# A change to a kernel

A Trainium2 kernel in Tile. Each change is traced through the code before it is run; then its result is given, and at the end why.

## The inputs

From the reference program:

~~~python
D_MODEL = 1024
BATCH = 1
SEQ = 512
DEPTH = 1
POOL_WINDOWS = (2, 4, 8, 16)
POOL_GROUPS = len(POOL_WINDOWS)
POOL_GROUP_DIM = D_MODEL // 16
POOL_WIDTH = POOL_GROUPS * POOL_GROUP_DIM
ATTN_PATTERNS = ((128, 1), (512, 4), (2048, 16))
N_ATTN_GROUPS = len(ATTN_PATTERNS)
HEAD_DIM = 64
HEADS_PER_GROUP = 4
N_ATTN_HEADS = N_ATTN_GROUPS * HEADS_PER_GROUP
ATTN_WIDTH = N_ATTN_HEADS * HEAD_DIM
ATTN_OUT_WIDTH = HEADS_PER_GROUP * HEAD_DIM
ROPE_THETA = 10000.0
BLOCK = 128
N_BRANCHES = 2
IN_WIDTH = POOL_WIDTH + 3 * ATTN_WIDTH + N_BRANCHES * D_MODEL
D_FF = ((8 * D_MODEL // 3 + 255) // 256) * 256
N_MOD = 9
EPS = 1e-6
kernel_name = "hybrid_pool_dilated_attn_macaron_block"
_drawn_inputs = setup_inputs
def setup_inputs(seed: int = 0) -> dict:
    key = jax.random.key(seed)
    ks = jax.random.split(key, 20)
    f32 = jnp.float32
    def lin(k, shape, fan_in, scale=1.0):
        return jax.random.normal(k, shape, f32) * (scale * fan_in ** -0.5)
    def gain(k, shape):
        return 1.0 + 0.05 * jax.random.normal(k, shape, f32)
    x = jax.random.normal(ks[0], (BATCH, SEQ, D_MODEL), f32)
    c = jax.random.normal(ks[1], (BATCH, D_MODEL), f32)
    offset = jax.random.randint(ks[2], (BATCH, 1), 0, 1024, dtype=jnp.int32)
    positions = (jnp.arange(SEQ, dtype=jnp.int32)[None, :] + offset).astype(jnp.int32)
    return {
        "x": x,
        "c": c,
        "positions": positions,
        "w_ada": lin(ks[3], (DEPTH, D_MODEL, N_MOD * D_MODEL), D_MODEL, 0.5),
        "b_ada": 0.02 * jax.random.normal(ks[4], (DEPTH, N_MOD * D_MODEL), f32),
        "g_norm_ffn1": gain(ks[5], (DEPTH, D_MODEL)),
        "w_ffn1_in": lin(ks[6], (DEPTH, D_MODEL, 2 * D_FF), D_MODEL),
        "w_ffn1_out": lin(ks[7], (DEPTH, D_FF, D_MODEL), D_FF),
        "g_norm_mix": gain(ks[8], (DEPTH, D_MODEL)),
        "w_in": lin(ks[9], (DEPTH, D_MODEL, IN_WIDTH), D_MODEL),
        "w_pool": lin(ks[10], (DEPTH, POOL_GROUPS, POOL_GROUP_DIM, POOL_GROUP_DIM), POOL_GROUP_DIM),
        "pool_scale": 1.0 + 0.1 * jax.random.normal(ks[11], (DEPTH, POOL_WIDTH), f32),
        "w_pool_branch": lin(ks[12], (DEPTH, POOL_WIDTH, D_MODEL), POOL_WIDTH),
        "w_attn_branch": lin(ks[13], (DEPTH, ATTN_OUT_WIDTH, D_MODEL), ATTN_OUT_WIDTH),
        "w_out": lin(ks[14], (DEPTH, D_MODEL, D_MODEL), D_MODEL),
        "g_norm_ffn2": gain(ks[15], (DEPTH, D_MODEL)),
        "w_ffn2_in": lin(ks[16], (DEPTH, D_MODEL, 2 * D_FF), D_MODEL),
        "w_ffn2_out": lin(ks[17], (DEPTH, D_FF, D_MODEL), D_FF),
        "g_final": gain(ks[18], (D_MODEL,)),
    }
def setup_inputs(seed=0):
    import zlib
    import numpy as np
    out = dict(_drawn_inputs(seed))
    spreads = {}
    factors = {'b_ada': 3.467,
     'g_norm_ffn1': 6.783,
     'g_norm_mix': 6.995,
     'pool_scale': 3.797,
     'g_norm_ffn2': 7.656}
    for name, (base, spread) in spreads.items():
        noise = np.random.default_rng([zlib.crc32(name.encode()), seed]).standard_normal(out[name].shape)
        drawn = base * np.exp(spread * noise) if base else spread * noise
        out[name] = __import__('jax').numpy.asarray(drawn.astype(out[name].dtype))
    for name, factor in factors.items():
        out[name] = (out[name] * factor).astype(out[name].dtype)
    return out
~~~

## The kernel

This version passes the check below. Parts that the changes do not touch are left out, as marked.

~~~python
from contextlib import ExitStack
import numpy as np
import concourse.bass as bass
import concourse.tile as tile
from concourse import mybir
F32 = mybir.dt.float32
F32R = mybir.dt.float32r
I32 = mybir.dt.int32
AF = mybir.ActivationFunctionType
OP = mybir.AluOpType
P = 128
T = 512
HT = 256
D = 1024
# ... lines 15 to 23 left out
TWO_PI = 2.0 * np.pi
def _cw_parts():
    parts, rest = [], TWO_PI
    for bits in (8, 8, 8):
        e = int(np.floor(np.log2(rest)))
        s = 2.0 ** (bits - 1 - e)
        c = np.floor(rest * s) / s
        parts.append(float(np.float32(c)))
        rest -= c
    parts.append(float(np.float32(rest)))
# ... lines 34 to 39 left out
def _blocks(w, c0, c1, j):
    rows = (w[:D // 2], w[D // 2:])
# ... lines 42 to 47 left out
def lay_ffn(w_in, w_out, first, plain, block_parts):
# ... lines 49 to 58 left out
    for part, (k0, k1) in enumerate(PARTS):
# ... lines 60 to 62 left out
        tiles = [_fmajor(w_out[k0 * P:k1 * P], np.arange(m * P, (m + 1) * P)) for m in range(KT)]
# ... lines 64 to 68 left out
def lay_mix(w_in, w_pb, w_ab, w_out):
    ch = []
    w_pb = w_pb[POOLED]
    def qk(g):
        for base in (256, 1024):
            for hp in (0, 1):
                ch.append(_fmajor(w_in, base + (4 * g + 2 * hp) * 64 + np.arange(P)))
# ... lines 76 to 93 left out
    for m in range(KT):
        ch.append(_fmajor(w_out, np.arange(m * P, (m + 1) * P)))
    return ch
FIRST = 4
RING = 6 * 1024 + 512 + 128
SHIFT = 16
# ... lines 100 to 106 stand in the diff
def pairs_before(n, part):
    k1 = PARTS[part][1]
    return k1 if part + 1 == len(PARTS) else k1 + 2
def chunk_widths():
    outs = [D] * (KT // 2 * (len(PARTS) - 1)) + [(FT - PARTS[-1][0]) * P] * KT
    f1 = [2 * FIRST * P] * KT + [D] * (2 * (FT - FIRST)), outs
    mix = [D] * 24 + [4 * P] * 2 + ([D] * 4 + [4 * P] * 2) * (KT // 2 - 1) + [D] * KT
    return f1, mix, ([D] * (2 * FT), outs)
class Kernel:
# ... lines 116 to 118 left out
    def plan(self):
# ... lines 120 to 136 left out
        def blocks(recs, plus=False):
# ... lines 138 to 147 left out
            for need, src, make in ((0, r11, None), (1, x0, (x0, r12, r11, add)), (2, x1, (x1, r22, x0, add)), (3, r21, None),
                                    (3, r12, (r12, r22, r12, not plus and add)), (3, r22, None),
                                    (3, x2, (x2, r21, x1, not plus and add))):
                for j, x in enumerate((r11, r12, r22, r21)):
                    if x == src or (make and x in make):
                        self.last[n + j] = len(self.order)
                self.order.append((D, n + need, src, make))
        def shift(i):
            self.shifted.update(range(len(self.order) - i, len(self.order)))
        def ffn(n, ins, outs, first):
# ... lines 158 to 161 left out
            for part, (k0, k1) in enumerate(PARTS):
                while j < pairs_before(n, part):
# ... lines 164 to 171 left out
                if part in BLOCK_PARTS[n]:
# ... lines 173 to 190 left out
        self.pos, self.held, self.retired, self.half = 0, None, [], None
        self.small, self.smalls = None, []
        self.at, self.start, self.top = {}, {}, 0
# ... lines 194 to 196 left out
    def fetch(self, n=None):
        n = len(self.order) - 1 if n is None else min(n, len(self.order) - 1)
        while self.fetched <= self.order[n][1]:
            i = self.fetched
            name, off, w = self.loads[i]
            free = self.small if self.small is not None and w <= T else self.free
# ... lines 203 to 229 left out
        w, u, at, pieces = self.order[i][0], self.unit(i), self.top, []
# ... lines 231 to 247 left out
    def split_hi(self):
        held = max(self.pos - 1, 0) if self.held is None else self.held
# ... lines 250 to 255 left out
        if got is None:
            assert i >= self.pos, "no room"
            return False
        self.start[i] = self.top
        self.at[i], self.top = got
        self.fetch(i)
        assert self.fetched > self.order[i][1], "no buffer"
# ... lines 263 to 270 left out
        for y, x in parts:
            self.nc.scalar.activation(self.hi[:, y], r[:, x], AF.Copy)
# ... lines 273 to 276 left out
    def split_lo(self):
# ... lines 278 to 286 left out
        for n in [n for n in self.buf if self.last[n] == i]:
            b = self.buf.pop(n)
            if not any(b is x for x in self.retired):
                (self.small if any(b is x for x in self.smalls) else self.free).append(b)
    def look(self, ahead=3):
        if self.held is not None:
# ... lines 293 to 295 left out
    def take(self):
        i = self.pos
        self.split(i)
        assert self.done > i
# ... lines 300 to 312 left out
    def nb(self):
        b = self.banks[self.bi % len(self.banks)]
        self.bi += 1
        return b
    def ada_fetch(self, j, n=1):
        t = self.ada_free.pop(0) if self.ada_free is not None else self.adaw.tile([P, D], F32, name="ada")
        for c in np.split(np.arange(D), n):
            c = slice(c[0], c[-1] + 1)
            self.nc.sync.dma_start(t[:, c], self.a["wada"][j * P:(j + 1) * P, c])
        self.adat[j] = t
    def ada_do(self, j, n=1):
        t, mod = self.adat.pop(j), self.mod[:, j:j + 1]
        for i in range(n):
            c = slice(i * D // n, (i + 1) * D // n)
            o = self.part if i else mod
            self.nc.vector.scalar_tensor_tensor(t[:, c], t[:, c], 1.0, self.cond[:, c], op0=OP.mult, op1=OP.mult,
# ... lines 329 to 341 left out
    def bg(self):
# ... lines 343 to 400 left out
    def norm_u(self, n, k, hs, t, rest=True):
# ... lines 402 to 433 left out
    def out_tail(self, ms, ksrc, gate, nxt, squares):
        nc = self.nc
        tiles, starts, put, rest = {}, {}, [], self.spare()
        A, Bh = slice(0, HT), slice(HT, T)
        step = None
        self.held = self.pos
        for h, hs in enumerate((A, Bh)):
            for m in ms:
# ... lines 442 to 453 left out
                for i, (hi, lo, uh, ul) in enumerate(ks):
                    if h == 1 and m == ms[1] and i == 3:
                        self.stats_t(rest[0], A)
                    if h == 1 and m == ms[2] and i == 1:
                        self.spread(rest[0], A)
# ... lines 459 to 474 left out
    def out_end(self, ms, ksrc, gate):
        nc = self.nc
        v, g = nc.vector, nc.gpsimd
        tiles = {}
        A, Bh = slice(0, HT), slice(HT, T)
        rA, rB = self.spare()
        self.held = self.pos
        def scaled(m, hs):
            nc.scalar.activation(self.O[m][:, hs], self.H[m][:, hs], AF.Copy, scale=self.g(3)[:, m:m + 1])
        def final(e, m, hs, r):
            o = self.O[m][:, hs]
            e.tensor_tensor(o, o, r[:, hs], op=OP.mult)
        def store(m0, m1, hs, queue):
            queue.dma_start(self.out[m0 * P:m1 * P, hs].rearrange("(m p) t -> p m t", p=P), self.OO[:, m0:m1, hs])
        for h, hs in enumerate((A, Bh)):
            for m in ms:
# ... lines 491 to 499 left out
                for i, (hi, lo, uh, ul) in enumerate(tiles[m]):
                    if h and m == ms[1] and i == n // 2:
                        self.stats_t(rA, A)
                    if h and m == ms[2] and i == n // 2:
                        self.spread(rA, A)
                        nc.scalar.activation(self.R[:, A], rA[:, A], AF.Copy)
# ... lines 506 to 526 left out
        def warm(n):
            for _ in range(n):
# ... lines 529 to 535 left out
        nc.scalar.activation(self.R[:, Bh], rC[:, Bh], AF.Copy)
        for e, j, queue in ((v, 0, nc.sync), (v, 3, nc.scalar), (v, 4, nc.sync), (v, 5, nc.scalar), (g, 1, nc.sync),
                            (v, 6, nc.scalar), (v, 7, nc.sync), (g, 2, nc.scalar)):
            final(e, j, Bh, self.R if e is g else rB)
            store(j, j + 1, Bh, queue)
    def head(self, n, banks, table, between=()):
        nc = self.nc
        A, Bh = slice(0, HT), slice(HT, T)
        self.held = self.pos
        stepA, stepB = self.stepA, self.norm_steps(n, Bh)
        w = [self.take() for _ in banks]
        both, late = list(range(4)), (0, 1, 2)
        steps = [(k, late) for k in range(4)] + [(k, (3,)) for k in range(4)] + [(k, both) for k in range(4, KT)]
        for h, hs in enumerate((A, Bh)):
            for i, (k, which) in enumerate(steps if h == 0 else [(k, both) for k in range(KT)]):
# ... lines 551 to 561 left out
                for j in which:
                    self.mm3(banks[j][:, hs], *w[j][k], self.UH[k][:, hs], self.UL[k][:, hs], k == 0, k == KT - 1)
# ... lines 564 to 570 left out
        self.held = None
    def work(self, name, w):
        return self.wk[name][:, :w]
    def ffn_post(self, j, s, pb):
# ... lines 575 to 577 left out
        nc.vector.tensor_tensor(h, s, pb, op=OP.mult)
# ... lines 579 to 581 left out
        nc.scalar.activation(hh, h, AF.Copy)
# ... lines 583 to 601 left out
    def u_steps(self, n):
# ... lines 603 to 606 left out
        def split(i, u):
            x = u if i < 3 else u.rearrange("p (k t) -> p k t", k=4)
            parts = [lambda: nc.scalar.activation(self.S[i][0], x, AF.Copy),
# ... lines 610 to 615 left out
        def minus(o, x, y):
            return lambda: v.scalar_tensor_tensor(o, x, -1.0, y, op0=OP.mult, op1=OP.subtract)
# ... lines 618 to 625 left out
    def later(self, n, f):
        self.put.append((self.now + n, f))
# ... lines 628 to 639 left out
    def duo(self, n, j, first, last, extra):
        nc, v = self.nc, self.nc.vector
        copy = lambda o, x, f=1.0: nc.scalar.activation(o, x, AF.Copy, scale=f)
        early = first is not None
# ... lines 644 to 651 left out
        A, B, C = self.nb(), self.nb(), self.nb()
# ... lines 653 to 656 left out
        silu = lambda h, bank: nc.scalar.activation(q(s)[:, :, h, :], r(bank), AF.Silu)
        def mult():
            v.tensor_tensor(c, s, c, op=OP.mult)
        def high():
            copy(self.HHall[:, j % NH * T:(j % NH + 2) * T], c)
        def low():
            x = slice(j % NH * T, (j % NH + 2) * T)
# ... lines 664 to 670 stand in the diff
            if i == 6:
                v.tensor_tensor(q(c)[:, :, 1, :], r(u3), r(p5), op=OP.subtract)
            late = i == 2 and n == 0 and j == PLAIN[0]
            if not late:
                self.look(3 if early and i < 4 else 4)
            self.product(bank, u, start, 0 if i else extra)
            self.step()
            if n == 0 and i in ROWS.get(j, ()):
                self.bg()
            if i == 0:
                copy(C, A)
                if first:
                    first()
                    self.free += self.rawx[:1]
            elif i == 1:
                copy(p5, B)
            elif i == 2:
# ... lines 688 to 699 stand in the diff
        if last:
            mult()
            high()
            low()
        elif then:
# ... lines 705 to 713 stand in the diff
            self.later(2, low)
    def block_hidden(self, j):
        nc, v = self.nc, self.nc.vector
        at = lambda i, n=1: self.wide[:, i * HT:(i + n) * HT]
        two, one = slice(j % NH * T, (j % NH + 2) * T), slice(j // 2 % 2 * 3 * HT, (j // 2 % 2 + 1) * 3 * HT)
        sub = lambda o, x, y: lambda: v.tensor_tensor(at(o), at(x), at(y), op=OP.subtract)
        minus = lambda o, x, y: lambda: v.scalar_tensor_tensor(at(o), at(x), -1.0, at(y), op0=OP.mult, op1=OP.subtract)
        high = lambda o, x: lambda: nc.scalar.activation(o, x, AF.Copy)
# ... lines 722 to 725 left out
    def out_blocks(self, n, k0):
        nc, v, M = self.nc, self.nc.vector, self.nc.tensor.matmul
        gate = self.mod[:, 24 * n + 16:24 * n + 24]
        copy = lambda o, x: nc.scalar.activation(o, x, AF.Copy)
        r = lambda x: x.rearrange("p (m t) -> p m t", m=2)
        x = self.banks[self.bi % 6:] + self.banks[:self.bi % 6]
        spare = [b for b in self.B if not any(b is y for y in x)]
        A, B, C, U = x[:2], [x[2], spare[0]], [x[5], x[3]], [spare[1], x[4]]
        self.banks, self.bi = C + B + A, 0
# ... lines 735 to 745 left out
        def gated(m, h, x):
            y = self.H[m] if h is None else self.H[m][:, h * HT:(h + 1) * HT]
            v.scalar_tensor_tensor(y, x, (gate if m < 4 else self.minus)[:, m % 4 if m > 3 else m:m % 4 + 1], y,
                                   op0=OP.mult, op1=OP.add)
        def lower(banks, h):
            return lambda: [gated(m, h, banks[m // 2][:, m % 2 * HT:(m % 2 + 1) * HT]) for m in range(4)]
        def sums(h, banks):
            for i in range(2):
                y = ev[:, 2 * i:2 * i + 2, h, :]
                v.tensor_tensor(y, y, r(banks[i]), op=OP.add)
        for i, (banks, u, start) in enumerate(((A, 6, True), (B, 5, True), (A, 4, False), (C, 1, False), (A, 3, False),
# ... lines 757 to 759 left out
            for m in range(4):
                o = banks[m // 2][:, m % 2 * HT:(m % 2 + 1) * HT]
# ... lines 762 to 769 left out
            for y in range(2):
                if i == 0:
                    copy(C[y], A[y])
                elif i == 1:
                    copy(ev[:, 2 * y:2 * y + 2, 1, :], r(B[y]))
                elif i == 2:
                    copy(ev[:, 2 * y:2 * y + 2, 0, :], r(A[y]))
                elif i == 4:
                    copy(U[y], A[y])
            if i == 4:
                lower(C, 0)()
            elif i == 5:
                sums(1, U)
            elif i == 6:
# ... lines 784 to 786 left out
                self.later(1, lower(A, 1))
    def ffn2(self):
        self.put, self.now = [], 0
        self.negate(2)
        bk = [self.nb() for _ in range(4)]
        adds, (s2, s1, s0, last) = self.u_steps(2)
        self.head(2, bk, AF.Silu, adds[:3])
        self.todo = [s0[0], adds[3], s0[1], s2[0], adds[4], s2[1], s1[0], adds[5], s1[1]]
        do = lambda n: [self.todo.pop(0)() for _ in range(n)]
        for j in range(2):
            self.ffn_post(j, self.ffn_silu(j, bk[2 * j]), bk[2 * j + 1])
# ... lines 798 to 810 left out
    def block_later(self, j):
        for i, f in zip((1, 1, 1, 1, 3, 3, 4, 4), self.block_hidden(j)):
            self.later(i, f)
    def negate(self, n):
        self.minus = self.mod[:, 0:4]
        self.nc.vector.tensor_scalar(self.minus, self.mod[:, 24 * n + 20:24 * n + 24], -1.0, None, op0=OP.mult)
# ... lines 817 to 819 left out
    def open_ffn(self, last=False):
# ... lines 821 to 827 left out
        self.wk.update({x: self.ev[:, i * T:(i + 1) * T] for i, x in enumerate(("p5", "u2", "u3"))})
        self.Xall = xp.tile([P, 4 * D], F32, name="X")
        a11, a21, a12, a22 = (self.Xall[:, i * D:(i + 1) * D] for i in range(4))
# ... lines 831 to 840 left out
    def ffn(self, n, j, last=None):
        nc, v = self.nc, self.nc.vector
        gate = self.mod[:, 24 * n + 16:24 * n + 24]
        def beside():
            if n == 0:
                self.bg()
                if part == 0:
                    self.bg()
        for part, (k0, k1) in enumerate(PARTS):
            tail = part + 1 == len(PARTS)
            extra = 0 if part and part - 1 in BLOCK_PARTS[n] else 1
            while j < pairs_before(n, part):
# ... lines 853 to 863 left out
            if part in BLOCK_PARTS[n]:
# ... lines 865 to 868 left out
            if not tail:
                for m in range(0, KT, 2):
# ... lines 871 to 877 left out
                    for i, b in enumerate(bs):
                        for k in range(nk if m else 0):
                            self.mm3(b, *w[nk * i + k], *hk[k], k == 0, k == nk - 1)
                        v.scalar_tensor_tensor(self.H[m + i], b, gate[:, m + i:m + i + 1], self.H[m + i],
                                               op0=OP.mult, op1=OP.add)
                        if n == 0 and part:
                            self.later((6, 13)[i], self.bg) if m + 2 == KT else self.bg()
# ... lines 885 to 888 left out
            def ks(m):
                w = self.take()
                self.split_hi()
                return [(hi, lo, *hk[k]) for k, (hi, lo) in enumerate(w)]
# ... lines 893 to 904 left out
            for m in range(3 if n else 4):
                if m > 1:
                    bs.append(self.nb())
                    for k, x in enumerate(ks(m)):
                        self.mm3(bs[m], *x, k == 0, k == nk - 1)
                v.scalar_tensor_tensor(self.H[m], bs[m], gate[:, m:m + 1], self.H[m], op0=OP.mult, op1=OP.add)
                add = self.sumsq(m, self.H[m])
                if n == 2:
                    nc.scalar.activation(self.O[m], self.H[m], AF.Copy, scale=self.g(3)[:, m:m + 1])
# ... lines 914 to 922 left out
    def beside_out(self, part):
        if part == 0:
            assert not self.adat
            self.ada_pool.close()
            self.ada_free, self.ada_stop = [self.cs, self.AR], 40
# ... lines 928 to 934 left out
        if part == len(PARTS) - 1:
            assert self.ada_next == 40 and not self.adat, self.ada_next
            self.ada_free = None
            self.retired = self.rawx
            self.free = [b for b in self.free if not any(b is x for x in self.rawx)]
            assert not self.todo
# ... lines 941 to 943 left out
    def mix_sums(self, x, slots):
# ... lines 945 to 949 left out
        def hi(i):
            H[i] = slots[i][0]()
            nc.scalar.activation(H[i], x[i], AF.Copy)
# ... lines 953 to 956 left out
        def last():
            u = x[3].rearrange("p (k t) -> p k t", k=4)
            nc.scalar.activation(self.S[3][0], u, AF.Copy)
# ... lines 960 to 966 left out
    def trig(self):
# ... lines 968 to 975 left out
        todo = [lambda: v.tensor_copy(ang, self.pi),
                lambda: v.tensor_scalar(ang, ang, self.invf, None, op0=OP.mult),
                lambda: v.tensor_scalar(n, ang, 1.0 / TWO_PI, None, op0=OP.mult),
# ... lines 979 to 981 left out
        for c in _cw_parts():
            todo.append(lambda c=c, src=src: v.scalar_tensor_tensor(r, n, -c, src, op0=OP.mult, op1=OP.add))
            src = r
        todo.append(lambda: v.tensor_scalar(r, r, lim, -lim, op0=OP.min, op1=OP.max))
        def sines():
            nc.scalar.activation(cs[:, :P], r, AF.Abs)
            nc.scalar.activation(cs[:, :P], cs[:, :P], AF.Sin, bias=self.hpi, scale=-1.0)
# ... lines 989 to 999 left out
    def rope_a(self, bank, dst, hp, classes, t, w):
        nc = self.nc
        nc.scalar.activation(t, bank, AF.Copy, scale=self.sign)
        for i in range(4):
            o = i ^ 1
            nc.sync.dma_start(w[32 * o:32 * o + 32], t[32 * i:32 * i + 32])
# ... lines 1006 to 1011 stand in the diff
        v.tensor_tensor(w, w, self.sin, op=OP.mult)
        v.tensor_tensor(d, d, w.rearrange("p (i c) -> p c i", c=classes), op=OP.add)
    def mm_tile(self, hooks=()):
        hooks = dict(hooks)
        self.look()
        w = self.take()
        b = self.nb()
        for k in range(KT):
            for f in hooks.get(k, ()):
                f()
            self.mm3(b, *w[k], self.UH[k], self.UL[k], k == 0, k == KT - 1)
        return b
    def at_tokens(self, u):
        kind, n, hp = u
        return (1, 2) if kind else (0,), slice(n * P, n * P + P)
    def at_scores(self, u):
        kind, n, hp = u
        nc = self.nc
        gs, toks = self.at_tokens(u)
        for i, g in enumerate(gs):
            for h in range(2):
                rows = slice(64 * h, 64 * h + 64)
                q, k = (x[g][rows, hp * T:hp * T + T] for x in (self.qt, self.kt))
# ... lines 1035 to 1038 left out
                S = self.bS[h][:, 2 * P * hp:2 * P * hp + 2 * P]
                nc.tensor.matmul(S[:, o], q[:, toks], k[:, ks], start=True, stop=True, skip_group_check=True)
    def at_exp(self, u):
        kind, n, hp = u
# ... lines 1043 to 1047 left out
        if kind == 0:
            mx, ls = self.m1[:, 4 * n + 2 * hp:4 * n + 2 * hp + 2], self.l1[:, 4 * n + 2 * hp:4 * n + 2 * hp + 2]
        else:
            mx, ls = self.st[:, n, 2 * hp:2 * hp + 2], self.st[:, n, 4 + 2 * hp:6 + 2 * hp]
        for h in range(2):
            cs = slice(h * 256 + c0, h * 256 + 256)
            S = self.bS[h][:, 2 * P * hp + c0:2 * P * hp + 2 * P]
            nc.vector.tensor_tensor_reduce(p[:, cs], S, mask[:, c0:], 1.0, 3.0 * NEG, op0=OP.add, op1=OP.max,
                                           accum_out=mx[:, h:h + 1])
        nc.vector.tensor_scalar(nb, mx, -0.125, None, op0=OP.mult)
        for h in range(2):
            cs = slice(h * 256 + c0, h * 256 + 256)
            nc.scalar.activation(p[:, cs], p[:, cs], AF.Exp, bias=nb[:, h:h + 1], scale=0.125,
                                 accum_out=ls[:, h:h + 1])
        self.prob[u] = p
    def at_turn(self, u):
        kind, n, hp = u
# ... lines 1065 to 1072 left out
        if len(blocks) == 4:
            nc.scalar.activation(pt, b, AF.Copy)
        else:
            for i in blocks:
                nc.scalar.activation(pt[:, i * P:i * P + P], b[:, i * P:i * P + P], AF.Copy)
        self.probT[u] = pt
    def at_values(self, u):
        kind, n, hp = u
        pt = self.probT.pop(u)
        first = 0 if kind or n else 1
        for j in range(first, 2):
            for h in range(2):
                hc = 64 * (2 * hp + h)
                x = self.v23[:, n, 256 * j + hc:256 * j + hc + 64] if kind else self.v1[:, n - 1 + j, hc:hc + 64]
                self.nc.tensor.matmul(self.bO[64 * h:64 * h + 64, P * hp:P * hp + P], x,
                                      pt[:, (2 * h + j) * P:(2 * h + j + 1) * P], start=j == first, stop=j == 1,
                                      skip_group_check=True)
        if hp == 1:
# ... lines 1091 to 1096 left out
    def at_merge(self):
# ... lines 1098 to 1105 left out
        nc.scalar.activation(e1, e1, AF.Exp, scale=0.125)
        nc.scalar.activation(e2, e2, AF.Exp, scale=0.125)
        v.tensor_tensor(d1, e1, self.l1, op=OP.mult)
        v.tensor_tensor(r4(d2), r4(e2), l23, op=OP.mult)
        v.tensor_tensor(d1, d1, d2, op=OP.add)
        v.reciprocal(d1, d1)
        v.tensor_tensor(self.f[:, :, :4], r4(e1), r4(d1), op=OP.mult)
        v.tensor_tensor(self.f[:, :, 4:], r4(e2), r4(d1), op=OP.mult)
    def at_fT(self, bank):
# ... lines 1115 to 1118 left out
        nc.scalar.activation(self.fT[:8], bank[:8], AF.Copy)
        v.tensor_tensor(self.fT[32:40], bank[:8], self.fT[:8], op=OP.subtract)
    def at_spread(self, banks):
        for i, b in enumerate(banks):
            hp, w = i // 2, i % 2
            self.nc.tensor.matmul(b, self.sel[:, (4 * w + 2 * hp) * 64:(4 * w + 2 * hp + 2) * 64], self.fT, start=True,
                                  stop=True)
    def at_y(self, banks):
        nc, v = self.nc, self.nc.vector
        for hp in range(2):
            x, y = self.o1[:, hp, :], self.o23[:, hp, :]
            v.tensor_tensor(x, x, banks[2 * hp], op=OP.mult)
            v.tensor_tensor(y, y, banks[2 * hp + 1], op=OP.mult)
            v.tensor_tensor(x, x, y, op=OP.add)
            nc.scalar.activation(self.YH[hp], x, AF.Copy)
        for hp in range(2):
            v.tensor_tensor(self.YL[hp], self.o1[:, hp, :], self.YH[hp], op=OP.subtract)
    def pool_diff(self, t, bank):
# ... lines 1137 to 1139 left out
        if t:
            p = self.v23.rearrange("p c f -> p (c f)")[:, 2 * T:2 * T + 528]
        d = self.kt[0][:, T * t:T * t + T]
        g.memset(p[:, :16], 0.0)
        nc.scalar.activation(p[:, 16:], bank, AF.Copy)
        src, w, bufs = p, 1, [a, b]
        have = {}
        while w < 2 * w0:
            rows = slice(0, P) if 2 * w <= w0 else slice(64, P)
            o = bufs[0] if src is not bufs[0] else bufs[1]
# ... lines 1150 to 1152 left out
        for half, w in ((0, w0), (1, 2 * w0)):
# ... lines 1154 to 1156 left out
            g.tensor_scalar(d[rows, 16:], s[rows, 32:], 1.0 / w, None, op0=OP.mult)
            g.tensor_tensor(d[rows, :16], s[rows, 16:32], ic, op=OP.mult)
            g.tensor_tensor(d[rows], d[rows], p[rows, 16:], op=OP.subtract)
        self.pd[t] = d
    def pool_map(self, high, low):
        nc = self.nc
        self.PH, self.PL = high, low
        banks = (self.bO, self.bS[0])
        for t in range(2):
            for r in range(2):
                rows = slice(64 * r, 64 * r + 64)
                nc.tensor.matmul(banks[r][64 * t:64 * t + 64], self.wpool[rows, t * P + 64 * r:t * P + 64 * r + 64],
                                 self.pd[t][rows], start=True, stop=True, skip_group_check=True)
        for r, b in enumerate(banks):
            sc = self.vecs[:, 104 + r:105 + r]
            nc.scalar.activation(self.PH[r], b, AF.Copy, scale=sc)
            nc.vector.scalar_tensor_tensor(self.PL[r], b, sc, self.PH[r], op0=OP.mult, op1=OP.subtract)
    def mix(self):
# ... lines 1175 to 1181 left out
        x = [mp.tile([P, D], F32, name=n) for n in ("PH", "YL", "YH")]
        two = lambda n: [t[:, i * T:(i + 1) * T] for t in [mp.tile([P, D], F32R, name=n)] for i in range(2)]
        wide = lambda pool, n: lambda: pool.tile([P, D], F32R, name=n)
        ma = outer.enter_context(tc.tile_pool(name="ma", bufs=1))
        with tc.tile_pool(name="rt", bufs=1) as self.rt, tc.tile_pool(name="aw", bufs=2) as self.aw, \
                tc.tile_pool(name="stp", bufs=1) as self.stp:
            self.qt = [ma.tile([P, 2 * T], F32, name=f"q{g}") for g in range(3)]
            self.kt = [ma.tile([P, 2 * T], F32, name=f"k{g}") for g in range(3)]
            self.v1 = ma.tile([P, D], F32, name="v1").rearrange("p (n f) -> p n f", n=4)
            self.v23 = ma.tile([P, 4, T], F32, name="v23")
            self.o1 = ma.tile([P, 2, T], F32, name="o1")
            self.o23 = self.qt[0].rearrange("p (a t) -> p a t", a=2)
            self.st, self.stn, self.f = (self.stp.tile([P, 4, 8], F32, name=x) for x in ("st", "stn", "f"))
            self.fT, self.sel = (self.stp.tile([64, T], F32R, name=x) for x in ("fT", "sel"))
            self.m1, self.l1 = (self.stp.tile([P, 16], F32, name=x) for x in ("m1", "l1"))
            masks = ma.tile([P, 3 * P], F32, name="masks")
            nc.sync.dma_start(masks, self.a["cst"][:, 163:547])
            self.mask = [masks[:, :256], masks[:, 128:]]
            self.wpool = ma.tile([P, 2 * P], F32, name="wpool")
# ... lines 1201 to 1217 stand in the diff
            self.look(1)
            self.held = self.pos
            w = self.take() + self.take()
            self.look(2)
            for n in range(4):
# ... lines 1223 to 1229 left out
                for k in range(KT):
                    hi, lo = w[k]
                    M(b[:, :256], self.UH[k][:, ts], hi, start=k == 0, stop=False)
                    M(b[:, :256], self.UH[k][:, ts], lo, start=False, stop=False)
                    M(b[:, :256], self.UL[k][:, ts], hi, start=False, stop=k == KT - 1)
# ... lines 1235 to 1246 stand in the diff
                sc, old = pipe
                todo = [(self.at_values, old), (self.at_turn, sc), (lambda f: f(), between), (self.at_scores, new),
                        (self.at_exp, new)]
                h = {5: [lambda f=f, u=u: f(u) for f, us in todo for u in us]}
                for k, f in extra:
                    h.setdefault(k, []).append(f)
                pipe[0], pipe[1] = list(new), sc
                return h
            todo = [x for n in range(4) for x in ([(0, n, hp) for hp in range(2)], [])]
            rest = []
            for g in (1, 2):
                for dst in (self.qt[g], self.kt[g]):
                    for hp in range(2):
                        b = self.mm_tile(hooks(todo.pop(0), rest + [(7, self.bg)]))
                        rt = [self.scratch(2 * i + hp)[:, :T] for i in range(2)]
                        self.rope_a(b, dst, hp, 4, *rt)
                        rest = [(6, lambda dst=dst, hp=hp, w=rt[1]: self.rope_b(dst, hp, 4, w))]
            g23 = [[(1, c, hp) for hp in range(2)] for c in range(4)]
            uc = {}
            def by_class(c):
# ... lines 1267 to 1276 stand in the diff
                if not v4:
                    v4.append(ma.tile([P, 2 * D], F32R, name="v23"))
                return v4[0][:, i * D:(i + 1) * D]
            sums, last = self.mix_sums(x + [self.qt[2]], [[wide(ma, "k2"), wide(mp, "uc")],
                                       [wide(ma, "v1"), wide(ma, "k0")], [lambda: half(0), lambda: half(1)]])
            nxt = lambda: sums.pop(0)()
            b = self.mm_tile(hooks(g23[0], [(2, lambda: by_class(1)), (3, nxt)]))
            self.pool_diff(1, b)
            self.held = self.pos
            w = [x for _ in range(4) for x in self.take()]
# ... lines 1287 to 1290 left out
            beside = [(1, 7, nxt), (2, 2, nxt), (2, 3, clear), (2, 6, self.bg), (2, 7, nxt), (3, 2, self.at_swap), (3, 2, nxt),
                      (3, 3, nxt), (3, 6, nxt), (3, 7, self.bg)]
            for c in range(4):
                mid = [lambda c=c: by_class(c + 1)] if c in (1, 2) else []
                hk = hooks(g23[c + 1] if c < 3 else [], [(k, f) for n, k, f in beside if n == c], mid)
# ... lines 1296 to 1306 left out
                v.tensor_copy(self.v23[:, c, :], b)
            self.held = None
            gates = [self.mm_tile(hooks([], [(2, nxt), (5, self.at_merge), (7, nxt)]))]
            pool_map = lambda: self.pool_map(two("PH"), two("PL"))
            gates.append(self.mm_tile({1: [self.bg, nxt], 3: [nxt], 6: [pool_map, lambda: self.at_fT(self.bS[1])]}))
            rest = [b for b in self.banks if b not in gates] + [self.bS[0]]
            spread = [self.bS[1], self.bO] + self.bT
            self.banks, self.bi = gates + rest + spread, 2
            at = [t[:, i * T:(i + 1) * T] for t in (self.qt[1], self.kt[1]) for i in range(2)]
            sig = lambda i: lambda: nc.scalar.activation(at[i], gates[i], AF.Sigmoid)
            gates.append(self.mm_tile({1: [nxt, sig(0)], 2: [sig(1)], 4: [lambda: self.at_spread(spread)]}))
            self.YH, self.YL = two("YH"), two("YL")
            self.at_y(spread)
            gates.append(self.mm_tile({1: [sig(2)]}))
            sig(3)()
            assert not sums
        self.merge_out(at, last, ma)
        outer.close()
    def gate_duo(self, s, c, p5, last, rest):
        nc, v = self.nc, self.nc.vector
        copy = lambda o, x: nc.scalar.activation(o, x, AF.Copy)
# ... lines 1328 to 1331 left out
        A, B, C = self.nb(), self.nb(), self.nb()
# ... lines 1333 to 1335 left out
        for i, (bank, u, start) in enumerate(((A, lambda: blk(lo4, T1), True), (B, lambda: S(0), True),
                                              (A, lambda: S(1), False), (C, lambda: blk(hi4, T1), False),
# ... lines 1338 to 1342 left out
            if not i:
                rest(2)
            self.product(bank, u(), start, not i)
            if i == 0:
                copy(C, A)
                if last:
                    last()
            elif i == 1:
                copy(p5, B)
                rest()
            elif i == 2:
                copy(q(c, 0), r(A))
            elif i == 3:
                sig(q(s, 0), r(C))
            elif i == 4:
                copy(q(c, 1), r(A))
            elif i == 6:
# ... lines 1360 to 1362 left out
    def merge_out(self, ready, last, ma):
        nc, tc = self.nc, self.tc
        v = nc.vector
        with tc.tile_pool(name="mg", bufs=1) as mg:
            sc = [mg.tile([P, 2 * T], F32, name=x) for x in ("gs", "gc")]
            p5, raw = mg.tile([P, T], F32, name="p5"), mg.tile([P, D], F32, name="raw")
            self.free.append(raw)
            self.small = [self.tr[:, :T], mg.tile([P, T], F32, name="narrow")]
            self.smalls = list(self.small)
            self.X, self.retired = [self.AR, self.cs], []
            self.ready = True
            MH, ML = {}, {}
            def place(t, *ms):
                for i, m in enumerate(ms):
                    MH[m], ML[m] = t[:, 2 * i * T:(2 * i + 1) * T], t[:, (2 * i + 1) * T:(2 * i + 2) * T]
            tile_of = lambda pool, n, w=2: pool.tile([P, w * T], F32R, name=n)
            def branch(m):
# ... lines 1380 to 1382 left out
                if rest:
# ... lines 1384 to 1389 left out
                def merge():
                    v.tensor_tensor(gp, sp, pb, op=OP.mult)
                    v.tensor_tensor(ga, sa, ab, op=OP.mult)
                    v.tensor_tensor(gp, gp, ga, op=OP.add)
                def parts():
                    if m > 5:
                        place(tile_of(ma, ("q1", "k1")[m % 2]), m)
                    nc.scalar.activation(MH[m], gp, AF.Copy)
                    v.tensor_tensor(ML[m], gp, MH[m], op=OP.subtract)
                rest.extend([merge, parts])
            rest = []
            do = lambda n=1: [rest.pop(0)() for _ in range(n)]
            for j in MERGED[::2]:
                if j < 6:
                    if j == 4:
                        self.retired = [raw]
                        self.free = [b for b in self.free if b is not raw]
                    self.gate_duo(*sc, p5, last, do)
                    last = None
                for m in (j, j + 1):
                    if m < 4:
                        place(tile_of(*((ma, "q0"), (ma, "o1"), (mg, "m3"), (ma, "q2"))[m]), m)
                    elif m == 4:
                        place(tile_of(ma, "v23", 4), 4, 5)
                    branch(m)
            self.ready = False
            self.ada_free, self.ada_stop, self.ada_depth = [ma.tile([P, D], F32, name=x) for x in ("k0", "k2", "v1")], 72, 2
# ... lines 1417 to 1424 left out
            self.bg()
            kl.append(ks(1))
            do()
            self.bg()
# ... lines 1429 to 1431 left out
                    for k in range(ka, kb):
                        self.mm3(bs[m], *kl[m][k], k == 0, k == KT - 1)
            for m in range(5):
                if m > 1:
                    bs.append(self.nb())
                    for k, x in enumerate(ks(m)):
# ... lines 1438 to 1444 stand in the diff
            self.ada_free = None
            self.banks, self.bi = self.B[:6], 0
            self.out_tail((5, 6, 7), ks, gate, 2, lambda m: sc[m % 2][:, m // 6 * T:(m // 6 + 1) * T])
    def build(self):
        nc, tc, ctx, a = self.nc, self.tc, self.ctx, self.a
        ctx.enter_context(tc.manual_schedule())
# ... lines 1451 to 1465 left out
        self.AR = tl("AR", 2 * T)
        self.acc, self.R = self.AR[:, :T], self.AR[:, T:]
        self.mod, self.part = tl("mod", 72), tl("part", 1)
        self.hpi, self.r4 = tl("hpi", 1), tl("r4", 4)
        early = ExitStack()
        ep = early.enter_context(tc.tile_pool(name="early", bufs=1))
        el = lambda n, w, dt=F32: ep.tile([P, w], dt, name=n)
        self.cond = el("cond", D)
        self.ones = tl("ones", P)
        self.invf, self.sign, self.icnt, self.ident = cst[:, 0:1], cst[:, 1:2], cst[:, 3:35], cst[:, 35:163]
        self.cst = cst
        self.cs = el("cs", 2 * T)
        self.cos, self.sin = self.cs[:, :T], self.cs[:, T:]
# ... lines 1479 to 1483 left out
        self.banks, self.bi = self.B[:6], 0
        self.adat = {}
# ... lines 1486 to 1489 left out
        self.ada_free, self.ada_depth = None, 3
# ... lines 1491 to 1498 left out
        early.close()
# ... lines 1500 to 1502 left out
    def startup(self):
        nc, a = self.nc, self.a
        v, M = nc.vector, nc.tensor.matmul
        def warm(n, x):
            for _ in range(n):
# ... lines 1508 to 1538 left out
        for k in range(KT):
            if k == 5:
                v.tensor_tensor(s[k], self.H[k], self.H[k], op=OP.mult)
# ... lines 1542 to 1545 left out
            elif k % 2:
# ... lines 1547 to 1550 left out
        nc.scalar.activation(self.r4, self.B[7][:, ::P], AF.Sqrt, bias=self.eps, scale=1.0 / D)
        warm(3, self.H[7])
        g, b1 = self.g(0), self.vecs[:, 8:16]
        def scale(k):
            m = self.mod[:, 8 + k:9 + k]
            v.scalar_tensor_tensor(m, m, g[:, k:k + 1], b1[:, k:k + 1], op0=OP.mult, op1=OP.add)
        self.ada_do(8, 2)
        v.scalar_tensor_tensor(b1, b1, 1.0, g, op0=OP.add, op1=OP.mult)
        scale(0)
# ... lines 1560 to 1565 left out
        banks = list(self.B)
# ... lines 1567 to 1570 left out
        self.norm_u(0, 0, full, t, rest=False)
# ... lines 1572 to 1574 left out
        nc.scalar.activation(self.R, self.B[6], AF.Copy)
        self.Rn[0] = self.R
        self.norm_x(0, full, t)
        for k in range(KT):
            if k + 1 < KT:
# ... lines 1580 to 1583 left out
                scale(k + 1)
# ... lines 1585 to 1594 left out
            for (hi, lo), b in zip(w, banks):
                M(b, hi, self.UH[k], start=k == 0, stop=False)
            for (hi, lo), b in zip(w, banks):
                M(b, hi, self.UL[k], start=False, stop=False)
            for (hi, lo), b in zip(w, banks):
                M(b, lo, self.UH[k], start=False, stop=k == KT - 1)
        self.ada_next = self.ada_ahead = 16
        self.ada_stop = 24
# ... lines 1603 to 1606 left out
        for j in range(FIRST):
            self.split(self.pos + j)
            self.fetch()
            self.ffn_post(j, self.ffn_silu(j, banks[2 * j]), banks[2 * j + 1])
def constants():
    i = np.arange(P)
    invf = (ROPE_THETA ** (-np.arange(0, HEAD_DIM, 2) / HEAD_DIM)).astype(np.float32)
    sign = np.where(i % 64 < 32, 1, -1).astype(np.float32)
# ... lines 1615 to 1622 left out
    return np.concatenate([invf[i % 32][:, None], sign[:, None], np.zeros((P, 1), np.float32), cnt,
                           np.eye(P, dtype=np.float32),
                           neg(k >= q), neg(k <= q), neg((k <= q) & ((q - k) % 4 == 0))], axis=1)
def lay_inputs(x, c, positions, w_ada, b_ada, g_norm_ffn1, w_ffn1_in, w_ffn1_out, g_norm_mix, w_in, w_pool,
               pool_scale, w_pool_branch, w_attn_branch, w_out, g_norm_ffn2, w_ffn2_in, w_ffn2_out, g_final):
    A = np.asarray
    flat = lambda ch: np.concatenate([np.ascontiguousarray(x).ravel() for x in ch])
    col = lambda v: A(v).reshape(-1, P).T
    f1i, f1o = lay_ffn(A(w_ffn1_in)[0], A(w_ffn1_out)[0], FIRST, PLAIN[0], BLOCK_PARTS[0])
    f2i, f2o = lay_ffn(A(w_ffn2_in)[0], A(w_ffn2_out)[0], 0, PLAIN[2], BLOCK_PARTS[2])
# ... lines 1633 to 1650 left out
def kernel(**inputs):
# ... lines 1652 to 1657 left out
    out = nc.dram_tensor("out_0_dram", (D, T), F32, kind="ExternalOutput").ap()
# ... lines 1659 to 1662 left out
~~~

## The check

Each version is built for the chip and then run in the instruction-level simulator with its race detector on. The run must end, and the outputs must be finite and agree with the reference within bounds. A version can fail by a data race, a semaphore race, a deadlock, NaN or inf, wrong values, a read of memory that it has not written, or a refusal by the build. The simulator fills memory that was never written with NaN and refuses most reads of bytes that still belong to an earlier tile. Tile gives a tile its slot at its first write; tiles of one tag take their slots in the order in which the code first writes them, while other ready work may be reordered; a deadlock over slots is found when the kernel is built.

## Change 1, to the kernel above

~~~diff
--- before.py
+++ after.py
@@ -100,7 +100,7 @@
 PLAIN = {0: 6, 2: 4}
 PARTS = ((0, 4), (4, 8), (8, 12), (12, 16), (16, 22))
 BLOCK_PARTS = {0: (1, 2, 3), 2: (0, 1, 2, 3)}
-ROWS = {8: (3, 6), 12: (3, 6), 16: (3, 6), 18: (0, 1, 3, 5, 6), 20: range(5)}
+ROWS = {8: (3, 6), 12: (3, 6), 16: (3, 6), 18: range(7), 20: range(3)}
 NH = 6
 MERGED = (6, 7, 0, 1, 2, 3, 4, 5)
 GATES = (2560, 3584)
@@ -664,7 +664,6 @@
             v.tensor_tensor(self.HLall[:, x], c, self.HHall[:, x], op=OP.subtract)
         part = next(i for i, (k0, k1) in enumerate(PARTS) if k0 <= j < k1)
         then = self.block_hidden(j) if part in BLOCK_PARTS[n] else None
-        ends = [pairs_before(n, i) for i in BLOCK_PARTS[n]]
         for i, (bank, u, start) in enumerate(((A, blk(lo4, T1), True), (B, S[0], True), (A, S[1], False),
                                               (C, blk(hi4, T1), False), (A, S[2], False), (B, S[3], False),
                                               (A, blk(hi4, T2), False))):
@@ -688,12 +687,9 @@
                 copy(u2, A, -1.0)
                 if late:
                     self.look(3)
-            elif i == 3 and not early:
-                silu(0, C)
             elif i == 4:
                 copy(u3, A, -1.0)
-                if early:
-                    silu(0, C)
+                silu(0, C)
             elif i == 6:
                 silu(1, A)
                 v.tensor_tensor(q(c)[:, :, 0, :], r(u2), r(B), op=OP.subtract)
@@ -705,9 +701,9 @@
             for f in (mult, *then[:4]):
                 self.later(1, f)
             for f in then[4:6]:
-                self.later(3 if early else 2, f)
+                self.later(3, f)
             for f in then[6:]:
-                self.later(4 if j + 2 in ends else 3, f)
+                self.later(4, f)
         else:
             self.later(1, mult)
             self.later(2, high)
@@ -1006,6 +1002,15 @@
         by = lambda x: x.rearrange("p (i c) -> p c i", c=classes)
         nc.vector.tensor_tensor(dst[:, hp * T:hp * T + T].rearrange("p (c i) -> p c i", c=classes), by(bank), by(self.cos),
                                 op=OP.mult)
+    def rope_two(self, banks, dst, t, w):
+        nc = self.nc
+        for hp in range(2):
+            nc.scalar.activation(t[:, hp * T:hp * T + T], banks[hp], AF.Copy, scale=self.sign)
+        for i in range(4):
+            o = i ^ 1
+            nc.sync.dma_start(w[32 * o:32 * o + 32], t[32 * i:32 * i + 32])
+        for hp in range(2):
+            nc.vector.tensor_tensor(dst[:, hp * T:hp * T + T], banks[hp], self.cos, op=OP.mult)
     def rope_b(self, dst, hp, classes, w):
         v = self.nc.vector
         d = dst[:, hp * T:hp * T + T].rearrange("p (c i) -> p c i", c=classes)
@@ -1201,17 +1206,16 @@
             nc.sync.dma_start(self.wpool, self.a["wpool"])
             bk = [self.nb() for _ in range(4)]
             uf = mp.tile([P, D], F32, name="uc")
-            self.ada_free, self.ada_stop, self.ada_depth = [uf, self.qt[1], self.kt[1]], 45, 3
+            self.ada_free, self.ada_stop, self.ada_depth = [uf] + x, 45, 4
             self.bg_fetch()
-            self.ada_free.append(self.AR)
             self.head(1, bk, AF.Exp, [self.bg] * 5)
             assert self.ada_next == 45 and not self.adat, self.ada_next
-            self.ada_free, self.ada_stop, self.ada_depth = [self.AR, uf], 58, 2
+            self.ada_free, self.ada_stop, self.ada_depth = list(x), 57, 2
             self.bg_fetch()
             to = [(self.qt[0], 0), (self.qt[0], 1), (self.kt[0], 0), (self.kt[0], 1)]
             sw = [self.qt[2][:, :T], self.qt[2][:, T:], self.kt[2][:, :T], self.kt[2][:, T:]]
-            for i in range(4):
-                self.rope_a(bk[i], *to[i], 1, self.v23[:, i, :], sw[i])
+            for i, x in enumerate((self.qt, self.kt)):
+                self.rope_two(bk[2 * i:2 * i + 2], x[0], self.v23[:, 2 * i:2 * i + 2, :].rearrange("p n t -> p (n t)"), x[2])
             free = [b for b in self.B if b not in bk]
             self.banks, self.bi = free[:3], 0
             self.bS, self.bT, self.bO = bk[:2], bk[2:], free[3]
@@ -1235,12 +1239,8 @@
                 nc.scalar.activation(self.v1[:, n, :], b[:, :256], AF.Copy)
                 for i in ((), (0, 1), (2,), (3,))[n]:
                     self.rope_b(*to[i], 1, sw[i])
-                if n == 1:
-                    self.ada_free += [self.v23.rearrange("p n f -> p (n f)")[:, i * D:(i + 1) * D] for i in range(2)]
                 if n:
                     self.bg()
-                if n == 2:
-                    self.ada_free = [t for t in self.ada_free if t is not uf]
             self.held = None
             pipe = [[], []]
             def hooks(new, extra=(), between=()):
@@ -1267,10 +1267,10 @@
                 uc[c] = (ma if c % 2 else mp).tile([P, D], F32R, name="v1" if c % 2 else "uc")
                 nc.scalar.activation(uc[c].rearrange("p (k i) -> p k i", k=KT),
                                      self.UHv.rearrange("p (k i c) -> p c k i", k=KT, c=4)[:, c], AF.Copy)
-            b = self.mm_tile(hooks([], rest + [(3, self.bg), (6, lambda: by_class(0)), (7, self.bg)]))
+            b = self.mm_tile(hooks([], rest + [(3, self.bg), (6, lambda: by_class(0))]))
             self.pool_diff(0, b)
-            assert self.ada_next == 58 and not self.adat, self.ada_next
-            self.ada_free, self.ada_stop, self.ada_depth = [self.AR], 61, 1
+            assert self.ada_next == 57 and not self.adat, self.ada_next
+            self.ada_free, self.ada_stop, self.ada_depth = [self.AR], 60, 1
             self.bg_fetch()
             v4 = []
             def half(i):
@@ -1438,7 +1438,7 @@
                         self.mm3(bs[m], *x, k == 0, k == KT - 1)
                 v.scalar_tensor_tensor(self.H[m], bs[m], gate[:, m:m + 1], self.H[m], op0=OP.mult, op1=OP.add)
                 add = self.sumsq(m, self.H[m])
-                for _ in range((2, 2, 2, 2, 1)[m]):
+                for _ in range(2):
                     self.bg()
                 add()
             assert self.ada_next == 72 and not self.adat, self.ada_next
~~~

### Trace

1. Diff in order.
 - `ROWS`: changes which product slots of pairs 18 and 20 call `bg`.
 - `duo`: `ends` removed; `silu(0, C)` always at i == 4; delays of `then[4:6]` and `then[6:]` fixed at 3 and 4.
 - `rope_two`: new; PSUM banks in pairs, `t` and `w` of width 2T, four DMAs per pair.
 - `mix` before `head`: `ada_free` becomes `[uf] + x`, depth 4.
 - `mix` after `head`: `ada_free` becomes `list(x)`, stop 57.
 - `mix` rope loop: `for i, x in enumerate((self.qt, self.kt))`.
 - V loop: the v23 halves no longer join the ada ring, and the `uf` filter goes.
 - Group-0 pool tile: one `bg` less; asserts become 57, next stop 60.
 - `merge_out`: two `bg` calls for every m.

2. `ROWS` count. Before: 2+2+2+5+5 = 16. After: 2+2+2+7+3 = 18-2 = 16. The total is unchanged, so the `ada_next == 40` assertion gets the same number of calls from these rows. How `bg` treats each call is left out.

3. `duo`. Does anything overwrite bank C between i == 3 and i == 4? C is written by `copy(C, A)` at i == 0 and by the product at i == 3; i == 4 multiplies into A. `silu(0, C)` writes the h = 0 half of s at i == 4, `silu(1, A)` the other half at i == 6. `mult` is deferred by `later(1, mult)` or runs after the loop, so both halves exist first. Closed. As for the delays, `then[4:6]` at 3 and `then[6:]` at 4 match `block_later`, whose tuple is (1, 1, 1, 1, 3, 3, 4, 4). Whether the last pair's steps precede `out_blocks` rests on lines left out.

4. `rope_two` operands. `self.v23[:, 2 * i:2 * i + 2, :]` is [P, 2, 512], flattened to [P, 1024]; hp selects 512 columns. ScalarE reads PSUM fp32 and writes SBUF: legal. The DMA swaps 32-partition blocks (o = i ^ 1) from t to w, each [32, 1024] fp32. For i = 0, w is `self.qt[2]`; for i = 1, `self.kt[2]`. `sw` still names their halves: `sw[0] = self.qt[2][:, :T]`, and hp = 0 lands there. `dst[:, hp*T:...]` gets bank times cos in natural order, which equals the old classes = 1 view. `rope_b(*to[i], 1, sw[i])` multiplies the same bytes by sin. Closed: every byte of `sw[i]` that `rope_b` reads was written by those DMAs.

5. Ada ring before `head`. `x` is `[mp.tile([P, D], F32, name=n) for n in ("PH", "YL", "YH")]`, three [P, 1024] fp32 tiles, the same shape as `uf`. `[uf] + x` holds four tiles at depth 4. The later F32R tile "uc" needs `uf` released; `uf` is last used by row 44 or earlier, before `by_class(0)`. It closes there. After `head`, `list(x)` is a copy of three tiles, made before the loop, so the ring itself keeps the right tiles.

6. Ada counts. The stop falls from 58 to 57 with one `bg` hook removed. Next 57 to 60 is three rows, as 58 to 61 was. The last span is 72 - 60 = 12 rows against 11, and `merge_out` has 2 + 2·5 = 12 calls against 11. The counts move together.

7. The rope loop rebinds a name. `for i, x in enumerate((self.qt, self.kt)):` is a plain for statement inside `mix`, so `x` remains after it as `self.kt`, the list of k0, k1, k2. Is `x` read later in `mix`? Yes: `sums, last = self.mix_sums(x + [self.qt[2]], [[wide(ma, "k2"), wide(mp, "uc")], ...`. Does anything printed between restore it? `todo = [x for n in range(4) for x in ...]` is a comprehension with its own scope, and lines 1223 to 1229 are unseen; no printed line assigns `x` again. So `mix_sums` receives kt[0], kt[1], kt[2], qt[2] instead of PH, YL, YH, qt[2].

8. Does the shape catch it? kt[g] is [P, 2 * T] = [P, 1024] F32, identical to [P, D]. No shape or dtype check fires.

9. What overlaps. Steps of `sums` run through `nxt`: at the second pool tile k = 3, then (1,7), (2,2), (2,7), (3,2), (3,3), (3,6), then the gate tiles. The scores run in `hooks` at k = 5: g23[0] on that pool tile, g23[1] at c = 0, g23[2] at c = 1, g23[3] at c = 2. `at_scores` for kind 1 reads `self.kt[g]` for g = 1, 2. The sums are formed in x[0..3] and then split; the forming lines are left out. In the call x[3] is qt[2], still read as queries until c = 2, k = 5, so its sum fits only from (2,7), the fourth step. The earlier steps would then form the first of the other sums, now in kt[0], over `self.pd[0] = kt[0][:, :T]`. That alone gives wrong values.

10. Slots. `hi(i)` does `H[i] = slots[i][0]()` then an activation from `x[i]`. For i = 0 this calls `ma.tile([P, D], F32R, name="k2")`. Pool `ma` has bufs=1, so the new k2 receives its slot at this first write only when the old k2, `self.kt[2]`, is released. The release depends on every accessor of the old tile. x[2] is now that tile, and `hi(2)` reads it into `half(0)`.

11. Which comes first, `hi(0)` or `hi(2)`? `half(0)` allocates a new "v23", whose old tile is read by `at_values` for g23[3]. The pipe puts scores at c = 2, turn at c = 3, values at the first gate tile k = 5. So `hi(2)` can run only from that tile's k = 7. The steps at (3,2), (3,3), (3,6) come earlier and need something to do; splitting into k2 is open after c = 2, k = 5. The exact order is in left-out lines, but the index order 0, 1, 2 and these constraints place `hi(0)` first.

12. Then the new k2's first write waits for old k2's release, while a read of old k2 stands behind it in program order. With `tc.manual_schedule()` the ScalarE activations `hi(0)` and `hi(2)` also share one in-order queue. The cycle cannot resolve, and Tile finds it while building. A similar tie exists for k0: the new "k0" for slots[1] is taken from old kt[0], which is x[0].

13. Weighing. The rope data, ada counts and silu move hold. The shadowed `x` aliases sums onto tiles whose slots the same sums must reuse. The slot cycle is met at the build, before any value is compared; if the hidden order avoided it, overwritten pool differences would give wrong values. The forecast is a deadlock at the build.

Verdict before the run: it deadlocks (chance of passing: 4 in 100).

### Result

The version deadlocked.

~~~text
DeadlockException: Deadlock detected!
Tile k2_4757 (needed by I-4758, InstActivation from kernel.py::948) is waiting for a slot of tag 'k2' (without tag= or offset=, a tile's tag is its name) of pool 'ma' (bufs=1); all of that tag's slots are held by k2_3520.
If the tiles on a line above must be live at the same time, raise bufs= for their tag or give some of them another tag.
  line 1659, in kernel: with tile.TileContext(nc) as tc, ExitStack() as ctx:
~~~

## Trying a fix

Steps 7 and 10 to 12 found this fault. `k2_4757` is the tile that `hi(0)` first writes; `k2_3520` is old `self.kt[2]`, kept live because the loop's `x` hands it to `mix_sums`. A repair must leave `x` naming PH, YL and YH; a fresh loop name does.

~~~diff
--- before.py
+++ after.py
@@ -1215,6 +1215,6 @@
             to = [(self.qt[0], 0), (self.qt[0], 1), (self.kt[0], 0), (self.kt[0], 1)]
             sw = [self.qt[2][:, :T], self.qt[2][:, T:], self.kt[2][:, :T], self.kt[2][:, T:]]
-            for i, x in enumerate((self.qt, self.kt)):
-                self.rope_two(bk[2 * i:2 * i + 2], x[0], self.v23[:, 2 * i:2 * i + 2, :].rearrange("p n t -> p (n t)"), x[2])
+            for i, y in enumerate((self.qt, self.kt)):
+                self.rope_two(bk[2 * i:2 * i + 2], y[0], self.v23[:, 2 * i:2 * i + 2, :].rearrange("p n t -> p (n t)"), y[2])
             free = [b for b in self.B if b not in bk]
             self.banks, self.bi = free[:3], 0
~~~

With `y` as the loop name, `mix_sums` gets PH, YL, YH and qt[2] as before the change, so old k2 is released after its last scores. The ada rows still balance: 3 + 8 + 1 calls carry 45 to 57, three reach 60, and 12 reach 72. The ring leaves PH, YL and YH before the sums. The risk is a fault in left-out lines of `duo` or `bg` that the deadlock hid; it weighs little. Chance of passing: 88 in 100.

The patched version passed the check.

The run confirms that the new loop name removes the deadlock and that the other hunks pass with it; none was tested alone, and the patched version was not run on a chip. The forecast's row counts take one row per `bg` call, a guess at left-out lines. The patch cures the fault and gives up no part of the change. A repair need not leave `x` naming PH, YL and YH: giving that list another name, at its definition and at its later uses, would do too.

## Why change 1 failed

The rule that decides the case, that a tag with bufs=1 has a single slot, comes from the message. The slot passes to a new tile of that tag only after the last access to the old tile, so an access to the old tile that cannot come before the new tile's first write closes a cycle.

Before the change no printed line of `mix` rebound `x` between its definition and the `mix_sums` call. The sums therefore worked in PH, YL, YH and qt[2], and none of these holds the slot that `hi(0)` needs. The message does not name the later access that closes the cycle; that is likely `hi(2)`.

On a chip. The build stops while the instructions are being ordered, so no program exists and nothing reaches a chip.

The trace in hindsight. The forecast was right. Step 7 decided it by following the loop name to the `mix_sums` call, and step 10 named the slot that the message reports. Two statements are not borne out by the run. Step 9 says the sums would be formed over `self.pd[0] = kt[0][:, :T]` and "That alone gives wrong values", but the build stopped at the deadlock, so no value was ever formed. Step 12 adds that "A similar tie exists for k0", but in the index order that step 11 assumes, the printed read of `x[0]`, in `hi(0)`, comes before anything is taken from `slots[1]`, and the message names only k2. Steps 9 and 11 rest on left-out lines for the order of the sum steps, and step 3 leaves the last pair before `out_blocks` open. The patched version keeps every other hunk and passes, so the silu move, the delays, the ada counts and `rope_two` hold together in the simulator.

To carry over. When a change adds a for loop or another assignment inside a method, check each name that it binds against later reads of the same name. Do so above all where the old and new values have the same shape, or where a tile behind the new value must give up its slot before such a read.
